# A change to a kernel

A Trainium2 kernel in raw Bass. Each change is traced through the code before it is run; then its result is given, and at the end why.

## The inputs

From the reference program:

~~~python
D_MODEL = 2048
BATCH = 1
SEQ = 256
DEPTH = 1
DEC_BATCH = 8
DEC_SEQ = 8
PAST_LEN = 2048
PAGE_SIZE = 128
ATT_HEADS = 8
HEAD_DIM = 128
D_ATT = ATT_HEADS * HEAD_DIM
D_CONV = D_MODEL - D_ATT
CONV_WIDTH = 3
DIL_PAIRS = ((128, 1), (512, 4), (2048, 16))
ATT_WINDOW = max(w for w, _ in DIL_PAIRS)
BAND_BLOCK = 128
ROPE_THETA = 10000.0
PEER_HEADS = 8
N_SUBKEYS = 128
N_EXPERTS = N_SUBKEYS * N_SUBKEYS
PEER_KEY_DIM = 256
PEER_TOPK = 16
PEER_TOKEN_BLOCK = 128
PLE_DIM = 256
DEEPNORM_ALPHA = (2.0 * DEPTH) ** 0.25
DEEPNORM_BETA = (8.0 * DEPTH) ** -0.25
LN_EPS = 1e-5
kernel_name = "hymba_dilated_conv_peer_decoder_step"
_drawn_inputs = setup_inputs
def setup_inputs(seed: int = 0) -> dict:
    key = jax.random.key(seed)
    ks = jax.random.split(key, 24)
    nrm = lambda k, shape, s: jax.random.normal(k, shape, jnp.float32) * s
    n_buf = min(ATT_WINDOW, PAST_LEN)
    d_in = 3 * D_ATT + 3 * D_CONV
    return {
        "x_prompt": nrm(ks[0], (BATCH, SEQ, D_MODEL), 1.0),
        "x_sample": nrm(ks[1], (DEC_BATCH, DEC_SEQ, D_MODEL), 1.0),
        "state_attn_k": nrm(ks[2], (DEPTH, DEC_BATCH, n_buf, ATT_HEADS, HEAD_DIM), 1.0),
        "state_attn_v": nrm(ks[3], (DEPTH, DEC_BATCH, n_buf, ATT_HEADS, HEAD_DIM), 1.0),
        "state_conv": nrm(ks[4], (DEPTH, DEC_BATCH, CONV_WIDTH - 1, D_CONV), 1.0),
        "p_prompt": nrm(ks[5], (DEPTH, BATCH, SEQ, PLE_DIM), 1.0),
        "p_sample": nrm(ks[6], (DEPTH, DEC_BATCH, DEC_SEQ, PLE_DIM), 1.0),
        "w_in": nrm(ks[7], (DEPTH, D_MODEL, d_in), D_MODEL ** -0.5),
        "w_conv": nrm(ks[8], (DEPTH, CONV_WIDTH, D_CONV), CONV_WIDTH ** -0.5),
        "w_out": nrm(ks[9], (DEPTH, D_MODEL, D_MODEL), D_MODEL ** -0.5 * DEEPNORM_BETA),
        "ln1_g": 1.0 + nrm(ks[10], (DEPTH, D_MODEL), 0.01),
        "ln1_b": nrm(ks[11], (DEPTH, D_MODEL), 0.01),
        "peer_wq": nrm(ks[12], (DEPTH, D_MODEL, PEER_HEADS * PEER_KEY_DIM), D_MODEL ** -0.5),
        "peer_subkeys": nrm(ks[13], (DEPTH, 2, N_SUBKEYS, PEER_KEY_DIM // 2), (PEER_KEY_DIM // 2) ** -0.5),
        "peer_u": nrm(ks[14], (DEPTH, N_EXPERTS, D_MODEL), D_MODEL ** -0.5),
        "peer_v": nrm(ks[15], (DEPTH, N_EXPERTS, D_MODEL), DEEPNORM_BETA),
        "ln2_g": 1.0 + nrm(ks[16], (DEPTH, D_MODEL), 0.01),
        "ln2_b": nrm(ks[17], (DEPTH, D_MODEL), 0.01),
        "ple_gate": nrm(ks[18], (DEPTH, D_MODEL, D_MODEL), D_MODEL ** -0.5),
        "ple_proj": nrm(ks[19], (DEPTH, PLE_DIM, D_MODEL), PLE_DIM ** -0.5),
    }
def setup_inputs(seed=0):
    import zlib
    import numpy as np
    out = dict(_drawn_inputs(seed))
    spreads = {}
    factors = {}
    for name, (base, spread) in spreads.items():
        noise = np.random.default_rng([zlib.crc32(name.encode()), seed]).standard_normal(out[name].shape)
        drawn = base * np.exp(spread * noise) if base else spread * noise
        out[name] = __import__('jax').numpy.asarray(drawn.astype(out[name].dtype))
    for name, factor in factors.items():
        out[name] = (out[name] * factor).astype(out[name].dtype)
    return out
~~~

## The kernel

This version passes the check below. Parts that the changes do not touch are left out, as marked.

~~~python
import concourse.bass as bass
from concourse import mybir
from contextlib import ExitStack
D = 2048
HEADS, DH = 8, 128
DA = HEADS * DH
DC = D - DA
TP, NB, NS = 256, 8, 8
TS = NB * NS
N = TS + TP
PAST = 2048
KT = D // 128
SCALE = float(DH) ** -0.5
ALPHA = 2.0 ** 0.25
EPS = 1e-5
TILES = [(0, TS), (TS, 128), (TS + 128, 128)]
PH, NK, TOPK = 8, 128, 16
NF = 2 * PH
# ... lines 19 to 27 left out
PARTS, OLD_P = 5, 3
KV_AT = (96, 112, 120, 48, 56, 64, 144)
KVS = len(KV_AT)
GAP = (1, 0, 1, 1, 0, 1, 1, 1)
SCOLS = GA * RA + TS + GB * RB
# ... lines 33 to 39 stand in the diff
VEC_ROWS = [(1, j) for j in range(PAIRS) if j not in PE_ROWS] + [(2, j) for j in range(PAIRS)]
R1, NPE = PAIRS - len(PE_ROWS), len(PE_ROWS)
# ... lines 42 to 47 stand in the diff
T_MID = [(t, g, g + (4 if t else 0)) for t in range(3) for g in range(4)]
OUT_BANKS = ((0, 1, 4, 5), (2, 3, 6, 7))
T_LAST = [(t, g, OUT_BANKS[t // 2][g]) for t in range(3) for g in range(4)]
BUILD_BANKS = (2, 3, 6, 7)
SCORES = [(t, g, 4 * (g % 2) + t - 1) for g in range(4) for t in (1, 2)] + [(0, g, g) for g in range(2)]
T_ROUNDS = [(T_ALL, 8), (T_MID, 4), (T_LAST, 4)]
def decoder_step(nc, x_p, x_s, st_k, st_v, k_parts, v_parts, st_c, p_p, p_s, w_in, w_conv, w_out, ln1_g, ln1_b,
# ... lines 55 to 64 left out
    KB = 1024
# ... lines 66 to 83 left out
    def at(name, shape, dt, off):
        used.append(name)
        return nc.alloc_sbuf_tensor_at(name, shape, dt, offset=BASE + off)
    raw = at("w_raw", [128, 2, KP, CW], f32, 0)
    whi = at("w_hi", [128, 2, KP, CW], f32r, 16 * KB)
    wlo = at("w_lo", [128, 2, KP, CW], f32r, 32 * KB)
    zrows = at("conv_rows_out", [2 + 2 * NB, DC], f32, 72 * KB + 8 * ZW * 4)
    sc0 = at("decode_peer_scores", [128, NF // 2, NK], f32, 40 * KB)
    cand0 = at("decode_candidates", [128, PH, TOPK, TOPK], f32, 64 * KB)
    hot0 = at("decode_one_hot", [128, PH, TOPK, TOPK], f32, 72 * KB)
    qkv_p = at("qkv_prompt", [128, 2, 3 * DA], f32, 48 * KB)
    ubuf = at("conv_u", [128, 8, ZW], f32, 72 * KB)
    zbuf = at("conv_z", [128, 8, ZW], f32, 72 * KB + 8 * ZW * 4)
    crow = at("conv_state_rows", [2 * NB, DC], f32, 72 * KB)
    kv = [at(f"cache_part{i}", [128, 2 * DA], f32, a * KB) for i, a in enumerate(KV_AT)]
    ln1 = at("ln1_gain_bias", [128, 2, D], f32, 48 * KB)
    qpt = at("peer_queries", [128, NF, N], f32, 64 * KB)
    gm = at("gate_matrix", [128, 2 * 128, NK], f32, 0)
    plew = at("ple_weights", [128, 2, D], f32, 0)
    ples = at("ple_out_early", [128, 3, D], f32, 16 * KB)
# ... lines 104 to 119 left out
    xt = at("x_tokens", [128, 3, D], f32, 128 * KB)
# ... lines 121 to 131 left out
    ring = [at(f"expert_rows{i}", [128, D], f32, (152 if i < DSLOT else 96 - 24) * KB + i * 8 * KB) for i in range(NSLOT)]
    xd2 = at("decode_out_tokens", [128, D], f32, 152 * KB)
    xt2 = at("prompt_out_tokens", [128, 2, D], f32, 0)
# ... lines 135 to 140 stand in the diff
    esta = at("one_hot_second", [128, 2, EG, NK], f32, 180 * KB)
    emov_l = at("one_hot_first_late", [128, 2, EG, NK], f32, 184 * KB)
    esta_l = at("one_hot_second_late", [128, 2, EG, NK], f32, 188 * KB)
# ... lines 144 to 148 left out
    top = at("top_values", [128, NF, TOPK], f32, S0)
    topi = at("top_keys", [128, NF, TOPK], u32, S0 + 1 * KB)
    topf = at("top_keys_f", [128, NF, TOPK], f32, S0 + 2 * KB)
    ctop = at("cand_top", [128, PH, TOPK], f32, S0 + 3 * KB)
    cidx = at("cand_index", [128, PH, TOPK], u32, S0 + 3 * KB + 512)
    cint = at("cand_rank_int", [128, 2, PH, TOPK], u32, S0 + 4 * KB)
    cflt = at("cand_rank", [128, 2, PH, TOPK], f32, S0 + 5 * KB)
    esel = at("expert_part", [128, 2, PH, TOPK], f32, S0 + 6 * KB)
    DECODE_SEL = (sc0[:, :, :], top, topi, topf, ctop, cidx, cint, cflt, esel, cand0, hot0)
    psc1 = at("first_peer_scores", [128, 2, 4, NK], f32, 56 * KB)
    psc2 = at("second_peer_scores", [128, 4, 4, NK], f32, 84 * KB)
    ctop_p = at("prompt_cand_top", [128, 2, PH, TOPK], f32, 92 * KB)
    esel_p = at("prompt_expert_part", [128, 2, 2, PH, TOPK], f32, 93 * KB)
    C0 = 48 * KB
    cand_c = at("chunk_candidates", [128, 2, TOPK, TOPK], f32, C0)
    hot_c = at("chunk_one_hot", [128, 2, TOPK, TOPK], f32, C0 + 2 * KB)
    top_c = at("chunk_top_values", [128, 4, TOPK], f32, C0 + 4 * KB)
    topi_c = at("chunk_top_keys", [128, 4, TOPK], u32, C0 + 4 * KB + 256)
    topf_c = at("chunk_top_keys_f", [128, 4, TOPK], f32, C0 + 4 * KB + 512)
    cidx_c = at("chunk_cand_index", [128, 2, TOPK], u32, C0 + 4 * KB + 768)
    cint_c = at("chunk_cand_rank_int", [128, 2, 2, TOPK], u32, C0 + 5 * KB)
# ... lines 170 to 177 stand in the diff
    off = [M0]
    def small(name, shape, dt, size):
        n = size
        for s in shape[1:]:
            n *= s
        t = at(name, shape, dt, off[0])
        off[0] += (n + 31) // 32 * 32
        return t
    ident = small("identity", [128, 128], f32, 4)
    subT = small("subkeys_T", [128, 2, NK], f32, 4)
    iota = small("iota", [128, NK], f32, 4)
    mx = small("row_max", [128, 4], f32, 4)
# ... lines 190 to 205 left out
    mc_add = small("new_mask_add", [128, NB, TS], bf16, 2)
    mc_mul = small("new_mask_mul", [128, NB, TS], bf16, 2)
    qpad = small("q_padded", [128, HEADS, 32], f32, 4)
    osb = small("decode_out", [128, 2 * DH], f32, 4)
    assert BASE + off[0] <= 229344, off[0]
    off[0] = shared
    idx_p = small("experts", [128, 2, PAIRS], u32, 4)
    idx_d = small("experts_decode", [128, 64], u32, 4)
# ... lines 214 to 220 stand in the diff
    subn = at("subkeys_rows", [128, 2, 128], f32, 76 * KB + 512)
    ctx = ExitStack()
    with ctx:
        PS = ctx.enter_context(nc.psum_tensor("psum", [128, 8, 512], f32))
        sem = lambda name: ctx.enter_context(nc.semaphore(name))
# ... lines 226 to 230 left out
        tp_done, th_ready, tl_ready = sem("transposed"), sem("t_hi_ready"), sem("t_lo_ready")
        dec_T = sem("decode_T_spread")
        small_T, small_ok = sem("small_transposed"), sem("small_copied")
        dstep = sem("dve_step")
# ... lines 235 to 247 left out
        att_ok, att_hi, att_lo, conv_lo = sem("attention_done"), sem("attention_hi"), sem("attention_lo"), sem("conv_lo_ready")
        var_ok, std_ok = sem("ln_var_ready"), sem("ln_std_ready")
        ln_ok = sem("ln_done")
        ln1_in, ln2_in = sem("ln1_in"), sem("ln2_in")
        sc_psum, sc_ok = sem("scores_psum"), sem("scores_copied")
        ch_ok = sem("chunk_selected")
        g_sub, g_exp = sem("gate_logits"), sem("gate_exp")
        u_in = [sem(f"row_slot{i}_in") for i in range(NSLOT)]
        d_in = [sem(f"decode_row_slot{i}_in") for i in range(DSLOT)]
        p_in = [sem(f"transposed_row_slot{i}_in") for i in range(2)]
        pt_ps, pt_ok, pd_mm, pd_rd = (sem("row_block_T_psum"), sem("row_block_T_copied"), sem("row_products"),
                                      sem("row_dots_read"))
        idx_ok, u_free, d_free = sem("experts_known"), sem("prompt_row_done"), sem("decode_row_done")
# ... lines 261 to 270 stand in the diff
        vl_d, vd_used = sem("v_lo_dve"), sem("v_piece_used")
        y_rd = sem("prompt_sums_read")
        y_zero = sem("decode_sums_zeroed")
        dots, gelu_ok = sem("dots_ready"), sem("gelu_ready")
        pack_rd, pack_in = sem("pack_ready"), sem("packed_in")
# ... lines 276 to 282 left out
        def T_part(use, t, g, low):
            k4, (c0, r) = slice(4 * g, 4 * g + 4), TILES[t]
            if t == 0 and use != 1:
                return (dec2 if use == 2 else dec)[:, k4, TS * low:TS * (low + 1)]
            if use == 2:
                return (thi2, tlo2)[low][:, k4, c0 - TS:c0 - TS + r]
            return (thi, tlo)[low][:, k4, c0:c0 + r]
# ... lines 290 to 322 stand in the diff
        GELU_AT = 114
# ... lines 324 to 327 left out
        def _(sp):
            copied = [0]
            def copies(count):
                n = (PAST - NS) * DA // 128
                for _ in range(count):
                    i = copied[0]
                    copied[0] += 1
                    src, dst = ((kst, oks), (vst, ovs))[i // 8 % 2]
# ... lines 336 to 347 left out
            sp.dma_start(ident[:, :], c_ident).then_inc(xd_in, 16)
            sp.dma_start(xt[0:TS, 0, :], xs_v).then_inc(xd_in, 16)
            load_piece(w_in, 0, 0, 0)
            sp.dma_start(xt[:, 1:3, :], xp_v).then_inc(x_in, 16)
# ... lines 352 to 354 left out
            for dst, src in ((cosb, c_cos), (sinb, c_sin), (mp_add, c_mp_add), (mp_mul, c_mp_mul),
                             (ms_add, c_ms_add), (ms_mul, c_ms_mul), (mc_add, c_mc_add),
                             (mc_mul, c_mc_mul), (iota, c_iota)):
                sp.dma_start(dst[...], src).then_inc(c2_in, 16)
# ... lines 359 to 363 left out
            def load_part(n):
# ... lines 365 to 367 left out
                src = k_parts[b * PARTS + i] if i < PARTS else v_parts[b * PARTS + i - PARTS]
                sp.dma_start(kv[n % KVS][:, :], src).then_inc(kv_in[n % KVS], 16)
# ... lines 370 to 417 left out
            sp.dma_start(xt[:, 1:3, :], xp_v).then_inc(x_in, 16)
            sp.dma_start(xt[0:TS, 0, :], xs_v).then_inc(x_in, 16)
# ... lines 420 to 428 left out
            for c in range(4):
# ... lines 430 to 435 stand in the diff
            sp.dma_start(pnat[:, 1:3, :], pp_v).then_inc(ple_in, 16)
# ... lines 437 to 441 left out
            for m in range(PIECES):
# ... lines 443 to 446 left out
                if m == 3:
                    sp.wait_ge(ab_mm, GROUPS)
# ... lines 449 to 458 left out
            sp.wait_ge(al_ok, NK)
# ... lines 460 to 523 left out
        def _(act):
# ... lines 525 to 534 left out
            def transposed_hi(use, first=0, last=12):
                for n in range(first, last):
                    t, g, bank = T_ROUNDS[use][0][n]
# ... lines 538 to 602 left out
            for i in range(2):
                A(dec[:, 4 * i:4 * i + 4, 0:TS], att[:, 4 * i:4 * i + 4, 0:TS], ACT.Copy)
                A(thi[:, 4 * i:4 * i + 4, TS:N], att[:, 4 * i:4 * i + 4, TS:N], ACT.Copy).then_inc(att_hi, 1)
            next_hi()
            act.wait_ge(conv_m, 1)
            A(thi[:, 8:16, TS:N], ubuf[:, :, 0:TP], ACT.Copy).then_inc(conv_hi, 1)
            for b in range(NB):
                A(dec[:, 8:16, b * NS:(b + 1) * NS], ubuf[:, :, Z0 + 10 * b:Z0 + 10 * b + NS], ACT.Copy).then_inc(conv_hi, 1)
# ... lines 611 to 621 left out
            def score_copy(n):
                act.wait_ge(sc_psum, n + 1)
                t, g, bank = SCORES[n]
# ... lines 625 to 627 left out
                A(dst.rearrange("p a c -> p (a c)"), PS[:, bank, :], ACT.Copy).then_inc(sc_ok, 1)
# ... lines 629 to 645 left out
            def gate_exp(n, t):
# ... lines 647 to 678 stand in the diff
                    m.then_inc(act_step, 1)
                    links[0] += 1
                    act.wait_ge(act_step, links[0])
                    v = emov[:, g % 2, :, :].rearrange("p a c -> p (a c)")
                    A(v, v, ACT.Relu, bias=1.0, scale=-1.0).then_inc(act_step, 1)
# ... lines 684 to 690 stand in the diff
                A(gm[:, EG * g:EG * g + EG, :].rearrange("p a c -> p (a c)"), PS[:, build_bank(g), :], ACT.Copy).then_inc(ev_a, 1)
            def ple_T_copy(t):
                c0, r = TILES[t]
                act.wait_ge(pT_psum, t + 1)
                A(pT[:, :, c0:c0 + r], PS[:, 6 + t % 2, 0:256].rearrange("p (a c) -> p a c", a=2)[:, :, 0:r], ACT.Copy).then_inc(pT_ok, 1)
            def ple_copy(n):
                c, t = divmod(n, 3)
                r = TILES[t][1]
# ... lines 699 to 705 stand in the diff
                    if q == 0 and i > 0:
                        act.wait_ge(pd_mm, i)
                    dst = (tokT if i < 0 else rowT)[:, 4 * q:4 * q + 4, :]
                    A(dst.rearrange("p a c -> p (a c)"), PS[:, 4 + q % 2, :], ACT.Copy).then_inc(pt_ok, 1)
# ... lines 710 to 714 left out
            for i in range(NPE):
# ... lines 716 to 720 left out
                if i == 8:
# ... lines 722 to 728 stand in the diff
            act.wait_ge(aT_ok, 1)
            act.wait_ge(ple_out, 32)
            one_hots(0)
            for g in range(GROUPS // 2):
# ... lines 733 to 758 stand in the diff
                    A(ghs[:, k % ST, :], gm[:, :, k], ACT.Copy).then_inc(ah_ok, 1)
# ... lines 760 to 762 left out
                if m == 0:
                    act.wait_ge(u_free, len(VEC_ROWS))
                A(vhi[m % HS][:, :], vrl[m % RL][:, :], ACT.Copy).then_inc(vh_ok, 1)
# ... lines 766 to 773 left out
            def sigmoids(c, bank):
# ... lines 775 to 777 left out
                A(gsig[0:TS, 0, :], PS[0:TS, bank, :], ACT.Copy).then_inc(gsum_a, 1)
# ... lines 779 to 788 left out
        def _(dve):
            V = nc.vector
            step = [0]
            def link(ins, base=None):
                step[0] += 1
                ins.then_inc(dstep, 1)
                dve.wait_ge(dstep, step[0] if base is None else base + step[0])
            def transposed_lo(use, first=0, last=12):
                for n in range(first, last):
                    t, g, bank = T_ROUNDS[use][0][n]
                    c0, r = TILES[t]
# ... lines 800 to 803 left out
            def prompt_out(h):
                dve.wait_ge(s_pv, h + 1)
                V.tensor_scalar(att[:, h, TS:N], PS[:, 4 + h % 2, 0:TP], 1.0, None, ALU.mult).then_inc(s_po, 1)
# ... lines 807 to 816 left out
            def rope(t):
                r = TILES[t][1]
                hd = 2 * HEADS
                src = (qkv_s[:, 0:2 * DA] if t == 0 else qkv_p[:, t - 1, 0:2 * DA]).rearrange("p (h d) -> p h d", h=hd)
# ... lines 821 to 1058 left out
            def top_candidates(sel, r, h1):
                h0 = 0
                _, top, topi, topf, ctop, cidx, _, _, _, cand, _ = sel
# ... lines 1062 to 1077 left out
            def top_ranks(sel, r, h1):
                h0 = 0
                _, _, _, _, ctop, cidx, cint, cflt, _, cand, _ = sel
# ... lines 1081 to 1090 left out
            def top_select(sel, r, h1, q):
                h0 = 0
                _, _, _, topf, _, _, _, cflt, esel, _, hot = sel
                full = [r, h1 - h0, TOPK, TOPK]
                fv = topf[0:r, 2 * h0:2 * h1, :].rearrange("p (h q) k -> p h q k", q=2)
                hv = hot[0:r, h0:h1, :, :]
                link(V.tensor_tensor(hv, cflt[0:r, q, h0:h1, :].unsqueeze(3).broadcast_to(full),
                                     iota[0:r, 0:TOPK].unsqueeze(1).unsqueeze(1).broadcast_to(full), ALU.is_equal))
                link(V.tensor_tensor(hv, hv, fv[:, :, q, :].unsqueeze(2).broadcast_to(full), ALU.mult))
                link(V.tensor_reduce(esel[0:r, q, h0:h1, :], hv, AX, ALU.add))
            def experts(n, t):
                hn = PH // 2 if t == 0 else PH
                tops, parts = head_values(t)
                g = gates[:, t, 0:hn * TOPK].rearrange("p (h k) -> p h k", h=hn)
                V.tensor_tensor(g, tops[:, 0:hn, :], tops[:, 0:hn, 0:1].broadcast_to([128, hn, TOPK]),
                                ALU.subtract).then_inc(g_sub, 1)
                e1, e2 = (parts[:, q, 0:hn, :].rearrange("p h k -> p (h k)") for q in range(2))
                if t != 1:
                    o = idx_d[:, :] if t == 0 else idx_p[:, t - 1, :]
                    link(V.scalar_tensor_tensor(out=o, in0=e1, scalar=float(NK), in1=e2, op0=ALU.mult, op1=ALU.add))
                if t == 2:
                    V.memset(mx[:, 0:1], 0.0).then_inc(idx_ok, 1)
                if t > 0:
                    V.memset(mx[:, 1:2], 0.0).then_inc(e_ok, 1)
            def gate_sums(n, t):
                hn = PH // 2 if t == 0 else PH
                g = gates[:, t, 0:hn * TOPK].rearrange("p (h k) -> p h k", h=hn)
                dve.wait_ge(g_exp, n + 1)
                sums = ctop if t == 0 else esum
                link(V.tensor_reduce(sums[:, 0:hn, 0], g, AX, ALU.add))
                link(V.reciprocal(sums[:, 0:hn, 1], sums[:, 0:hn, 0]))
                link(V.tensor_tensor(g, g, sums[:, 0:hn, 1:2].broadcast_to([128, hn, TOPK]), ALU.mult))
            def select(t, c):
                dve.wait_ge(sc_ok, 2 * c + t)
# ... lines 1125 to 1131 left out
                if t == 1:
                    V.memset(mx[:, 2:3], 0.0).then_inc(ch_ok, 1)
                    e1, e2 = (esel_p[:, 0, q, 2 * c:2 * c + 2, :].rearrange("p h k -> p (h k)") for q in range(2))
                    V.scalar_tensor_tensor(out=idx_p[:, 0, 2 * TOPK * c:2 * TOPK * (c + 1)], in0=e1, scalar=float(NK), in1=e2,
                                           op0=ALU.mult, op1=ALU.add).then_inc(idx_ok, 1)
# ... lines 1137 to 1141 left out
            select(2, 2)
            def prompt_dot(t, j):
# ... lines 1144 to 1150 stand in the diff
                dve.wait_ge(pd_mm, i + 1)
                if i > 0:
# ... lines 1153 to 1184 stand in the diff
                    if t == 1 and j % 6 == 0 and 1 <= j // 6 <= NPE:
# ... lines 1186 to 1208 stand in the diff
                if i < 64:
                    if i == 0:
                        dve.wait_ge(pack_in, 16)
                    V.scalar_tensor_tensor(out=g, in0=g, scalar=1.0, in1=ydec, op0=ALU.mult, op1=ALU.mult,
# ... lines 1213 to 1219 stand in the diff
                    dve.wait_ge(d_free, i)
                    V.scalar_tensor_tensor(out=ydec, in0=g, scalar=hdot[:, 0, i - 64:i - 63], in1=ydec,
                                           op0=ALU.mult, op1=ALU.add).then_inc(d_free, 1)
                if i == 63:
                    dve.wait_ge(d_free, 64)
                    V.memset(mx[:, 3:4], 0.0).then_inc(dots, 1)
            def moments(t, parts):
# ... lines 1227 to 1234 left out
            def centre(n, t, parts):
# ... lines 1236 to 1244 left out
                if t == 1:
                    V.memset(mx[:, 0:1], 0.0).then_inc(y_rd, 1)
            def finish(t):
                r = TILES[t][1]
                x = out_tile(t)
                V.scalar_tensor_tensor(out=x, in0=x, scalar=std[0:r, 1:2], in1=ln2[0:r, 1, :],
                                       op0=ALU.mult, op1=ALU.add).then_inc(ln_ok, 1)
            def decode_sums():
# ... lines 1253 to 1255 left out
                V.memset(mx[:, 2:3], 0.0).then_inc(xd_ok, 1)
# ... lines 1257 to 1262 left out
            for m in range(PIECES):
                k = m // 2
                if m % 2 == 0:
                    dve.wait_ge(ah_ok, k + 1)
                    V.tensor_tensor(gls[:, k % ST, :], gm[:, :, k], ghs[:, k % ST, :].bitcast(f32), ALU.subtract).then_inc(al_ok, 1)
# ... lines 1268 to 1302 left out
        def _(pe):
            MM, TR = nc.tensor.matmul, nc.tensor.transpose
            def transposes(use, first=0, last=12):
                plan, again = T_ROUNDS[use]
                for n in range(first, last):
                    t, g, bank = plan[n]
# ... lines 1309 to 1311 left out
                    for j in range(4):
                        src = out_tile(t) if use == 2 else xt[0:r, t, :]
# ... lines 1314 to 1510 left out
            pe.wait_ge(tl_ready, 24)
# ... lines 1512 to 1517 stand in the diff
                        m = MM(PS[64 * half:64 * half + r, bank, j * 128:(j + 1) * 128], qpt[:, f, c0:c0 + r],
                               subT[:, f % 2, :], start=True, stop=True)
                m.then_inc(sc_psum, 1)
            for c in range(4):
                pe.wait_ge(acc_free, 15 + c)
                if c >= 2:
                    pe.wait_ge(sc_ok, 2 * c - 2)
# ... lines 1525 to 1533 left out
            pe.wait_ge(sc_ok, 10)
            def part_transposes(n):
# ... lines 1536 to 1567 stand in the diff
                    m = MM(PS[:, build_bank(g), j * NK:(j + 1) * NK], seconds(g)[:, j, :], firsts(g)[:, j, :], start=True, stop=True)
                m.then_inc(ab_mm, 1)
            def row_block_T(i, q):
                if q >= 2:
                    pe.wait_ge(pt_ok, 4 * i + q + 3)
                if i < 0:
                    src = xt[:, 1, :]
                else:
                    src = prow[i % 2][:, :]
# ... lines 1577 to 1602 left out
            for n in range(12):
                c, t = divmod(n, 3)
                c0, r = TILES[t]
# ... lines 1606 to 1627 left out
            weight_transposes(0)
            pe.wait_ge(eT_ok, 2)
            pe.wait_ge(x_sc, 1)
            add_tokens(1, range(4)).then_inc(x_acc, 1)
            pe.wait_ge(aT_ok, 1)
            for g in range(GROUPS // 2):
                build(g)
# ... lines 1635 to 1651 stand in the diff
                    pe.wait_ge(al_ok, k + 1)
                pe.wait_ge(vl_d, m + 1)
                for t in range(2):
                    tc = slice(t * 128, (t + 1) * 128)
                    for c in range(2):
                        cc = slice(c * CW, (c + 1) * CW)
                        i = split_mm(PS[:, 4 * h + 2 * t + c, :], (ghs[:, k % ST, tc], gls[:, k % ST, tc]),
                                     (vhi[m % HS][:, cc], vlo[m % RL][:, cc]), False, k == NK - 1)
# ... lines 1660 to 1678 left out
def _rope_tables():
    import numpy as np
    half = DH // 2
# ... lines 1682 to 1756 left out
~~~

## The check

Each version is built for the chip and then run in the instruction-level simulator with its race detector on. The run must end, and the outputs must be finite and agree with the reference within bounds. A version can fail by a data race, a semaphore race, a deadlock, NaN or inf, wrong values, a read of memory that it has not written, or a refusal by the build. The simulator fills memory that was never written with NaN and refuses most reads of bytes that still belong to an earlier tile. The race detector takes semaphore waits and drains, with what follows from them, as order. Queue order serves between TensorE's matmuls and transposes, except in the row-tile case below; on another engine it does not order a compute instruction's write after an earlier compute instruction's read, whatever the distance. It also counts as data races, when nothing orders them, two engines on one PSUM bank and 32-partition quadrant, reads included; two matmuls from different row tiles of one tiling mode into one bank and quadrant; and two Pool instructions in which different Q7 cores both read or both write the same 16 partitions, the cores being counted from each operand's start partition. A wait on an engine's compute instruction covers its earlier compute instructions. Most reads of SBUF or PSUM bytes last written under another tensor's name are refused, padding included.

## Change 1, to the kernel above

~~~diff
--- before.py
+++ after.py
@@ -33,7 +33,7 @@
 ZW = 2 + TP + NB * (2 + NS)
 Z0 = 2 + TP
 IN_CHUNKS = (0, 1, 2, 3, 4, 5, 6, 7, 10, 11, 8, 9)
-NSLOT = 7
+NSLOT = 6
 DSLOT = 3
 PAIRS = PH * TOPK
 PE_ROWS = tuple(7 * i + 1 for i in range(18))
@@ -42,6 +42,7 @@
 HALF = D // 2
 EG = 4
 GROUPS = 2 * 128 // EG
+OPEN = GROUPS * 3 // 4
 PIECES = 2 * NK
 RL, HS, ST = 5, 3, 3
 T_ALL = [(t, g, (4 * t + g) % 8) for t in range(3) for g in range(4)]
@@ -135,6 +136,7 @@
     prow = [at(f"transposed_expert_rows{i}", [128, D], f32, a * KB) for i, a in enumerate((72, 184))]
     rowT = at("expert_rows_T", [128, KT, 128], f32, 176 * KB)
     tokT = at("prompt_tokens_T", [128, KT, 128], f32, 64 * KB)
+    xb = at("second_half_tokens", [128, D], f32, 120 * KB)
     diag = at("dot_diagonal", [128, 128], f32, 80 * KB)
     esum = at("gate_sums", [128, PH, 2], f32, 54 * KB)
     emov = at("one_hot_first_gated", [128, 2, EG, NK], f32, 176 * KB)
@@ -170,8 +172,12 @@
     cflt_c = at("chunk_cand_rank", [128, 2, 2, TOPK], f32, C0 + 5 * KB + 256)
     def chunk_sel(t, c):
         hs = slice(2 * c, 2 * c + 2)
-        return (psc1[:, c % 2, :, :] if t == 1 else psc2[:, c, :, :], top_c, topi_c, topf_c, ctop_p[:, t - 1, hs, :], cidx_c, cint_c, cflt_c,
-                esel_p[:, t - 1, :, hs, :], cand_c, hot_c)
+        if t == 1:
+            return (psc1[:, c % 2, :, :], top_c, topi_c, topf_c, ctop_p[:, 0, hs, :], cidx_c, cint_c, cflt_c,
+                    esel_p[:, 0, :, hs, :], cand_c, hot_c)
+        tops = ctop_p[:, 1, :, :].rearrange("p (a c) k -> p a c k", a=2)[:, :, c, :]
+        parts = esel_p[:, 1, :, :, :].rearrange("p q (a c) k -> p q a c k", a=2)[:, :, :, c, :]
+        return (psc2[:, c, :, :], top_c, topi_c, topf_c, tops, cidx_c, cint_c, cflt_c, parts, cand_c, hot_c)
     def head_values(t):
         return (ctop, esel) if t == 0 else (ctop_p[:, t - 1, :, :], esel_p[:, t - 1, :, :, :])
     M0 = 192 * KB
@@ -214,7 +220,7 @@
     gates = small("gates", [128, 3, 128], f32, 4)
     hdot = small("dots", [128, 3, 128], f32, 4)
     eT = small("expert_parts_T", [128, 2, 2, 128], f32, 4)
-    aT = small("expert_weights_T", [128, 128], f32, 4)
+    aT = small("expert_weights_T", [128, 2, 128], f32, 4)
     ghs = small("gate_matrix_hi", [128, ST, 2 * 128], f32r, 4)
     gls = small("gate_matrix_lo", [128, ST, 2 * 128], f32r, 4)
     assert BASE + off[0] <= 229344, off[0]
@@ -261,10 +267,11 @@
         e_ok, eT_ps, eT_ok = sem("expert_parts_ready"), sem("expert_parts_T"), sem("expert_parts_T_copied")
         a_ok, aT_ps, aT_ok = sem("weights_ready"), sem("weights_T"), sem("weights_T_copied")
         em_ok, es_a, es_d = sem("one_hot_first_ready"), sem("one_hot_second_act"), sem("one_hot_second_dve")
-        es_e, em_a = sem("one_hot_second_early"), sem("one_hot_first_act")
-        ab_mm, ev_a, ev_d = sem("gate_matrix_psum"), sem("gate_matrix_act"), sem("gate_matrix_dve")
+        em_a = sem("one_hot_first_act")
+        ab_mm, ev_a = sem("gate_matrix_psum"), sem("gate_matrix_act")
         act_step = sem("act_step")
         x_sc, x_acc = sem("x_scaled"), sem("x_in_sums")
+        xb_in, xa_in = sem("second_half_twice"), sem("first_half_twice")
         ple_out, ple_back = sem("ple_written"), sem("ple_read_back")
         v_raw = [sem(f"v_slot{i}_in") for i in range(RL)]
         ah_ok, al_ok, vh_ok = sem("gate_hi_ready"), sem("gate_lo_ready"), sem("v_hi_ready")
@@ -290,33 +297,22 @@
         slot_of = lambda n: (n + DSLOT) % NSLOT
         W_MAIN, W_GATE = (raw, whi, wlo), (graw, ghi, glo)
         ydec = xt[:, 0, :]
-        early = lambda g: GROUPS // 2 <= g < GROUPS * 3 // 4
-        by_dve = lambda g: g >= GROUPS * 3 // 4 and g % 4 == 3
-        deep = lambda g: g >= GROUPS // 2
+        deep = lambda g: g >= OPEN
+        first_act = lambda g: not deep(g)
+        second_act = lambda g: g < OPEN + 4 or g % 2 == 0
         def firsts(g):
             return (emov_l if deep(g) and g % 4 > 1 else emov)[:, g % 2, :, :]
         def seconds(g):
-            if early(g):
-                return gm[:, EG * g:EG * g + EG, :]
             return (esta_l if deep(g) and g % 4 > 1 else esta)[:, g % 2, :, :]
         def hots_free(g):
-            if g >= GROUPS // 2 + 4:
-                return g - 3
-            return GROUPS // 2 if deep(g) else g - 1
+            return g - 3 if g >= OPEN + 4 else OPEN if g >= OPEN + 2 else g - 1
         out_tile = lambda t: xd2[0:TS, :] if t == 0 else xt2[:, t - 1, :]
         def build_bank(g):
-            return BUILD_BANKS[g % 4] if g < GROUPS // 2 else BUILD_BANKS[g % 2]
-        def hots_act(g):
-            return sum(not by_dve(x) and not early(x) for x in range(g + 1))
-        def builds_act(g):
-            return sum(not by_dve(x) for x in range(g + 1))
-        def builds_dve(g):
-            return sum(by_dve(x) for x in range(g + 1))
-        first_act = lambda g: g < GROUPS // 2
-        def firsts_act(g):
-            return sum(first_act(x) for x in range(g + 1))
-        def firsts_dve(g):
-            return sum(not first_act(x) for x in range(g + 1))
+            return BUILD_BANKS[g % 2 if deep(g) else g % 4]
+        def seconds_act(g):
+            return sum(second_act(x) for x in range(g + 1))
+        def seconds_dve(g):
+            return sum(not second_act(x) for x in range(g + 1))
         U_AT = {(7 * i) // 4: i for i in range(64)}
         W_AT = {118 + (15 * i) // 8: 64 + i for i in range(64)}
         DECODE_AT = {**U_AT, **W_AT}
@@ -430,6 +426,11 @@
                 load_chunk(wq, c, 64 + c * PPC, 2 if c == 0 else 0, (2, 1, 2, 1))
             sp.wait_ge(ln_ok, 3)
             sp.dma_start(xt[TS:128, 0, :], xt[0:TS, 0, :]).then_inc(pack_in, 16)
+            for h in range(2):
+                sp.dma_start(xb[64 * h:64 * h + 64, :], xt[64:128, 2, :]).then_inc(xb_in, 16)
+            sp.wait_ge(tp_done, 24)
+            sp.wait_ge(xb_in, 32)
+            sp.dma_start(xt[64:128, 2, :], xt[0:64, 2, :]).then_inc(xa_in, 16)
             sp.wait_ge(w_lo_ready, 80)
             sp.dma_start(plew[:, :, :], wple_v).then_inc(ple_in, 16)
             sp.wait_ge(w_used, 80)
@@ -647,32 +648,35 @@
                 w = PAIRS // 2 if t == 0 else PAIRS
                 act.wait_ge(g_sub, n + 1)
                 A(gates[:, t, 0:w], gates[:, t, 0:w], ACT.Exp).then_inc(g_exp, 1)
-            def dots_gelu(n, t, w):
+            def dots_gelu(n, t, c0, w):
                 act.wait_ge(dots, n + 1)
-                A(hdot[:, t, 0:w], hdot[:, t, 0:w], ACT.Gelu).then_inc(gelu_ok, 1)
+                A(hdot[:, t, c0:c0 + w], hdot[:, t, c0:c0 + w], ACT.Gelu).then_inc(gelu_ok, 1)
             def parts_copy(n):
                 act.wait_ge(eT_ps, n + 1)
                 A(eT[:, n, :, :].rearrange("p a c -> p (a c)"), PS[:, n, 0:256], ACT.Copy).then_inc(eT_ok, 1)
             def weights_copy(n):
                 act.wait_ge(aT_ps, n + 1)
-                A(aT[:, :], PS[:, 2 + n, 0:128], ACT.Copy).then_inc(aT_ok, 1)
+                if n == 0:
+                    A(aT[:, 0, :], PS[:, 2, 0:128], ACT.Copy).then_inc(aT_ok, 1)
+                else:
+                    A(aT[:, 1, 64 * (n - 1):64 * n], PS[:, (3, 6)[n - 1], 0:64], ACT.Copy).then_inc(aT_ok, 1)
             links = [0]
             def one_hots(g):
                 n, c0 = g // (GROUPS // 2), EG * (g % (GROUPS // 2))
-                if early(g):
-                    act.wait_ge(pack_rd, 1)
-                elif g >= 2:
+                if g >= 2:
                     act.wait_ge(ab_mm, hots_free(g))
                 else:
                     act.wait_ge(u_free, R1)
                     act.wait_ge(pd_mm, NPE)
+                if g == OPEN + 2:
+                    act.wait_ge(pack_rd, 1)
                 for j in range(EG):
                     m = A(seconds(g)[:, j, :], iota[:, :], ACT.Abs, bias=eT[:, n, 1, c0 + j:c0 + j + 1], scale=-1.0)
                 m.then_inc(act_step, 1)
                 links[0] += 1
                 act.wait_ge(act_step, links[0])
                 v = seconds(g).rearrange("p a c -> p (a c)")
-                A(v, v, ACT.Relu, bias=1.0, scale=-1.0).then_inc(es_e if early(g) else es_a, 1)
+                A(v, v, ACT.Relu, bias=1.0, scale=-1.0).then_inc(es_a, 1)
                 if first_act(g):
                     for j in range(EG):
                         m = A(emov[:, g % 2, j, :], iota[:, :], ACT.Abs, bias=eT[:, n, 0, c0 + j:c0 + j + 1], scale=-1.0)
@@ -684,7 +688,7 @@
                     links[0] += 1
                     act.wait_ge(act_step, links[0])
                     for j in range(EG):
-                        m = A(emov[:, g % 2, j, :], emov[:, g % 2, j, :], ACT.Copy, scale=aT[:, c0 + j:c0 + j + 1])
+                        m = A(emov[:, g % 2, j, :], emov[:, g % 2, j, :], ACT.Copy, scale=aT[:, n, c0 + j:c0 + j + 1])
                     m.then_inc(em_a, 1)
             def build_copy(g):
                 act.wait_ge(ab_mm, g + 1)
@@ -699,7 +703,12 @@
                 act.wait_ge(ple_ps, n + 1)
                 A(ples[0:r, t, c * CW:(c + 1) * CW], PS[0:r, 6 + n % 2, :], ACT.Copy).then_inc(ple_ok, 1)
             def scale_tokens(t):
-                A(xt[:, t, :], xt[:, t, :], ACT.Copy, scale=ALPHA).then_inc(x_sc, 1)
+                if t == 1:
+                    A(xt[:, 1, :], xt[:, 1, :], ACT.Copy, scale=ALPHA).then_inc(x_sc, 1)
+                    return
+                act.wait_ge(xb_in, 32)
+                A(xt[0:64, 2, :], xt[0:64, 2, :], ACT.Copy, scale=ALPHA)
+                A(xt[64:128, 2, :], xb[64:128, :], ACT.Copy, scale=ALPHA).then_inc(x_sc, 1)
             def row_T_copies(i):
                 for q in range(4):
                     act.wait_ge(pt_ps, 4 * i + q + 5)
@@ -722,7 +731,7 @@
                     gate_exp(1, 2)
                 if i == 11:
                     parts_copy(1)
-            dots_gelu(0, 1, 128)
+            dots_gelu(0, 1, 0, 128)
             act.wait_ge(eT_ok, 2)
             weights_copy(0)
             scale_tokens(1)
@@ -733,26 +742,31 @@
                 if g + 1 < GROUPS // 2:
                     one_hots(g + 1)
                 build_copy(g)
-                if g == 12:
+                if g == GROUPS // 2 - 4:
                     gate_exp(2, 0)
-                if g >= GROUPS // 4 * 3 // 2:
-                    for x in range(2):
-                        one_hots(GROUPS // 2 + 2 * (g - GROUPS // 4 * 3 // 2) + x)
-            dots_gelu(1, 2, 128)
+                    dots_gelu(1, 2, 0, 64)
+            scale_tokens(2)
             weights_copy(1)
-            scale_tokens(2)
-            for g in range(GROUPS // 2, GROUPS):
-                if g + 3 < GROUPS and not by_dve(g + 3) and not early(g + 3):
-                    one_hots(g + 3)
-                if not by_dve(g):
-                    build_copy(g)
-            act.wait_ge(ev_a, builds_act(GROUPS - 1))
-            act.wait_ge(ev_d, builds_dve(GROUPS - 1))
+            act.wait_ge(aT_ok, 2)
+            one_hots(GROUPS // 2)
+            for g in range(GROUPS // 2, OPEN):
+                if g + 1 < OPEN:
+                    one_hots(g + 1)
+                build_copy(g)
+            for g in range(OPEN, OPEN + 4):
+                one_hots(g)
+            dots_gelu(2, 2, 64, 64)
+            weights_copy(2)
+            for g in range(OPEN, GROUPS):
+                build_copy(g)
+                if g + 4 < GROUPS and second_act(g + 4):
+                    one_hots(g + 4)
+            act.wait_ge(ev_a, GROUPS)
             act.wait_ge(pack_rd, 1)
             for m in range(PIECES):
                 k = m // 2
                 if m == GELU_AT:
-                    dots_gelu(2, 0, 64)
+                    dots_gelu(3, 0, 0, 64)
                 if m % 2 == 0:
                     if k >= ST:
                         act.wait_ge(vd_used, 2 * (k - ST) + 2)
@@ -1144,7 +1158,10 @@
                 n = VEC_ROWS.index((t, j))
                 g = ring[slot_of(n)][:, :]
                 dve.wait_ge(u_in[slot_of(n)], 16 * (n // NSLOT + 1))
-                V.scalar_tensor_tensor(out=g, in0=g, scalar=1.0, in1=xt[:, t, :], op0=ALU.mult, op1=ALU.mult,
+                if (t, j) == (2, 0):
+                    dve.wait_ge(xa_in, 16)
+                tokens = xb[:, :] if t == 2 and j >= 64 else xt[:, t, :]
+                V.scalar_tensor_tensor(out=g, in0=g, scalar=1.0, in1=tokens, op0=ALU.mult, op1=ALU.mult,
                                        accum_out=hdot[:, t, j:j + 1]).then_inc(u_free, 1)
             def pe_dot(i):
                 j = PE_ROWS[i]
@@ -1153,32 +1170,29 @@
                     dve.wait_ge(pd_rd, i)
                 V.scalar_tensor_tensor(out=diag[:, :], in0=PS[:, 2 + i % 2, 0:128], scalar=1.0, in1=ident[:, :], op0=ALU.mult,
                                        op1=ALU.mult, accum_out=hdot[:, 1, j:j + 1]).then_inc(pd_rd, 1)
-            def weigh(n, t, w):
+            def weigh(n, t, c0, w):
                 dve.wait_ge(gelu_ok, n + 1)
-                link(V.tensor_tensor(hdot[:, t, 0:w], hdot[:, t, 0:w], gates[:, t, 0:w], ALU.mult))
+                link(V.tensor_tensor(hdot[:, t, c0:c0 + w], hdot[:, t, c0:c0 + w], gates[:, t, c0:c0 + w], ALU.mult))
                 V.memset(mx[:, 2:3], 0.0).then_inc(a_ok, 1)
             def one_hots(g):
-                n, c0 = g // (GROUPS // 2), EG * (g % (GROUPS // 2))
-                dve.wait_ge(aT_ok, n + 1)
+                c0 = EG * (g - GROUPS // 2)
+                dve.wait_ge(aT_ok, 3)
                 dve.wait_ge(ab_mm, hots_free(g))
                 for j in range(EG):
                     c = c0 + j
-                    m = V.tensor_scalar(firsts(g)[:, j, :], iota[:, :], eT[:, n, 0, c:c + 1], aT[:, c:c + 1], ALU.is_equal, ALU.mult)
+                    m = V.tensor_scalar(firsts(g)[:, j, :], iota[:, :], eT[:, 1, 0, c:c + 1], aT[:, 1, c:c + 1], ALU.is_equal, ALU.mult)
                 m.then_inc(em_ok, 1)
-                if by_dve(g):
-                    for j in range(EG):
-                        m = V.tensor_scalar(seconds(g)[:, j, :], iota[:, :], eT[:, n, 1, c0 + j:c0 + j + 1], None, ALU.is_equal)
-                    m.then_inc(es_d, 1)
-            def build_copy(g):
-                dve.wait_ge(ab_mm, g + 1)
-                V.tensor_scalar(gm[:, EG * g:EG * g + EG, :].rearrange("p a c -> p (a c)"), PS[:, build_bank(g), :], 1.0, None,
-                                ALU.mult).then_inc(ev_d, 1)
+                if not second_act(g):
+                    V.tensor_tensor(seconds(g), iota[:, :].unsqueeze(1).broadcast_to([128, EG, NK]),
+                                    eT[:, 1, 1, c0:c0 + EG].unsqueeze(2).broadcast_to([128, EG, NK]),
+                                    ALU.is_equal).then_inc(es_d, 1)
             decode_sel = (DECODE_SEL, 128, PH // 2)
             after_dot = {1: {8: lambda: select(1, 3), 16: lambda: experts(0, 1), 24: lambda: gate_sums(0, 1),
                              32: lambda: select(2, 3), 44: lambda: experts(1, 2), 56: lambda: gate_sums(1, 2)},
                          2: {8: lambda: top_keys(*decode_sel), 16: lambda: top_keys_rest(*decode_sel),
                              24: lambda: top_candidates(*decode_sel), 32: lambda: top_ranks(*decode_sel),
-                             40: lambda: top_select(*decode_sel, 0), 48: lambda: top_select(*decode_sel, 1)}}
+                             40: lambda: top_select(*decode_sel, 0), 48: lambda: top_select(*decode_sel, 1),
+                             54: lambda: experts(2, 0), 72: lambda: weigh(1, 2, 0, 64), 80: lambda: gate_sums(2, 0)}}
             for t in (1, 2):
                 for j, row in enumerate(r for r in VEC_ROWS if r[0] == t):
                     prompt_dot(*row)
@@ -1186,23 +1200,21 @@
                         pe_dot(j // 6 - 1)
                     if j in after_dot[t]:
                         after_dot[t][j]()
-                    if t == 2 and j == 64:
-                        experts(2, 0)
-                        gate_sums(2, 0)
+                    if t == 2 and j == 80:
                         V.memset(mx[:, 1:2], 0.0).then_inc(pack_rd, 1)
+                    if t == 2 and j == 63:
+                        dve.wait_ge(u_free, R1 + 64)
+                        V.memset(mx[:, 3:4], 0.0).then_inc(dots, 1)
                     if t == 2 and j == 0:
                         dve.wait_ge(sc_ok, 10)
                     if t == 2 and j == 4:
-                        weigh(0, 1, 128)
+                        weigh(0, 1, 0, 128)
                 dve.wait_ge(u_free, R1 if t == 1 else len(VEC_ROWS))
                 dve.wait_ge(pd_rd, NPE)
                 V.memset(mx[:, 3:4], 0.0).then_inc(dots, 1)
-            weigh(1, 2, 128)
-            for g in range(GROUPS // 2, GROUPS + 3):
-                if g < GROUPS:
-                    one_hots(g)
-                if g - 3 >= GROUPS // 2 and by_dve(g - 3):
-                    build_copy(g - 3)
+            weigh(2, 2, 64, 64)
+            for g in range(OPEN, GROUPS):
+                one_hots(g)
             def decode_op(i):
                 g = ring[i % DSLOT][:, :]
                 dve.wait_ge(d_in[i % DSLOT], 16 * (i // DSLOT + 1))
@@ -1213,7 +1225,7 @@
                                            accum_out=hdot[:, 0, i:i + 1]).then_inc(d_free, 1)
                 else:
                     if i == 64:
-                        weigh(2, 0, 64)
+                        weigh(3, 0, 0, 64)
                         V.tensor_scalar(ydec[0:TS, :], ydec[0:TS, :], ALPHA, None, ALU.mult)
                         V.memset(ydec[TS:128, :], 0.0).then_inc(y_zero, 1)
                         dve.wait_ge(y_zero, 1)
@@ -1512,6 +1524,14 @@
             def peer_scores(n):
                 t, g, bank = SCORES[n]
                 c0, r = TILES[t]
+                if t == 2:
+                    for half in range(2):
+                        for j in range(4):
+                            f, x0 = 4 * g + 2 * half + j % 2, c0 + 64 * (j // 2)
+                            m = MM(PS[64 * half:64 * half + 64, bank, j * 128:(j + 1) * 128], qpt[:, f, x0:x0 + 64],
+                                   subT[:, j % 2, :], start=True, stop=True)
+                    m.then_inc(sc_psum, 1)
+                    return
                 for half in range(2 if t == 0 else 1):
                     for j in range(4):
                         f = 4 * g + j + 8 * half
@@ -1536,32 +1556,41 @@
                 pe.wait_ge(e_ok, n + 1)
                 src = head_values(n + 1)[1]
                 for q in range(2):
-                    m = TR(PS[:, n, q * 128:(q + 1) * 128], src[:, q, :, :].rearrange("p h k -> p (h k)"), ident[:, :])
+                    if n == 0:
+                        m = TR(PS[:, 0, q * 128:(q + 1) * 128], src[:, q, :, :].rearrange("p h k -> p (h k)"), ident[:, :])
+                        continue
+                    for a in range(2):
+                        for half in range(2):
+                            c0 = q * 128 + a * 64
+                            m = MM(PS[64 * half:64 * half + 64, 1, c0:c0 + 64],
+                                   src[:, q, 4 * a:4 * a + 4, :].rearrange("p h k -> p (h k)"),
+                                   ident[:, 64 * half:64 * half + 64], start=True, stop=True)
                 m.then_inc(eT_ps, 1)
             def weight_transposes(n):
                 pe.wait_ge(a_ok, n + 1)
-                TR(PS[:, 2 + n, 0:128], hdot[:, n + 1, :], ident[:, :]).then_inc(aT_ps, 1)
+                if n == 0:
+                    TR(PS[:, 2, 0:128], hdot[:, 1, :], ident[:, :]).then_inc(aT_ps, 1)
+                    return
+                for half in range(2):
+                    m = MM(PS[64 * half:64 * half + 64, (3, 6)[n - 1], 0:64], hdot[:, 2, 64 * (n - 1):64 * n],
+                           ident[:, 64 * half:64 * half + 64], start=True, stop=True)
+                m.then_inc(aT_ps, 1)
             def evacuated(g):
-                if by_dve(g):
-                    pe.wait_ge(ev_d, builds_dve(g))
-                else:
-                    pe.wait_ge(ev_a, builds_act(g))
+                pe.wait_ge(ev_a, g + 1)
             def add_tokens(t, cs):
                 for c in cs:
                     m = MM(PS[:, OUT_BANKS[t - 1][c], :], ident[:, :], xt[:, t, c * CW:(c + 1) * CW], start=True, stop=False)
                 return m
             def build(g):
                 if first_act(g):
-                    pe.wait_ge(em_a, firsts_act(g))
+                    pe.wait_ge(em_a, g + 1)
                 else:
-                    pe.wait_ge(em_ok, firsts_dve(g))
-                if by_dve(g):
-                    pe.wait_ge(es_d, builds_dve(g))
-                elif early(g):
-                    pe.wait_ge(es_e, g - GROUPS // 2 + 1)
+                    pe.wait_ge(em_ok, g - OPEN + 1)
+                if second_act(g):
+                    pe.wait_ge(es_a, seconds_act(g))
                 else:
-                    pe.wait_ge(es_a, hots_act(g))
-                back = 4 if g < GROUPS // 2 + 2 else 2
+                    pe.wait_ge(es_d, seconds_dve(g))
+                back = 4 if g < OPEN + 2 else 2
                 if g >= back:
                     evacuated(g - back)
                 for j in range(EG):
@@ -1635,17 +1664,20 @@
             pe.wait_ge(ev_a, GROUPS // 2)
             weight_transposes(1)
             pe.wait_ge(aT_ok, 2)
-            for g in range(GROUPS // 2, GROUPS):
+            for g in range(GROUPS // 2, OPEN):
                 build(g)
-                if g == GROUPS // 2 + 3:
+            pe.wait_ge(ev_a, OPEN)
+            weight_transposes(2)
+            pe.wait_ge(aT_ok, 3)
+            for g in range(OPEN, GROUPS):
+                build(g)
+                if g == OPEN + 3:
                     pe.wait_ge(x_sc, 2)
                     add_tokens(2, (2, 3)).then_inc(x_acc, 1)
             for i in range(2):
                 evacuated(GROUPS - 2 + i)
                 a = add_tokens(2, (i,))
             a.then_inc(x_acc, 1)
-            pe.wait_ge(ev_a, builds_act(GROUPS - 1))
-            pe.wait_ge(ev_d, builds_dve(GROUPS - 1))
             for m in range(PIECES):
                 k, h = m // 2, m % 2
                 if h == 0:
~~~

### Trace

1. Hunks in order.
- `NSLOT` goes 7 to 6, and `OPEN = 48` is new.
- `xb` is new at 120 KB, 8 KB long.
- `chunk_sel` regroups the t = 2 heads.
- `aT` becomes [128, 2, 128].
- Semaphores `es_e` and `ev_d` go; `xb_in` and `xa_in` come.
- `deep`, `first_act`, `second_act`, `hots_free` and `build_bank` are redefined.
- SP swaps token halves between `xt[:, 2]` and `xb`.
- ACT: `dots_gelu` takes column ranges, `weights_copy` gets three stages, and `one_hots` loses the early path. `gate_exp(2, 0)` moves from g = 12 to g = 28. The build loops are rewritten.
- DVE: `prompt_dot` may read `xb`, `weigh` takes ranges, and `after_dot` gains entries at 54, 72 and 80. Its builds are removed.
- PE: t = 2 scores are split by halves, transposes become identity matmuls, and the loops split at 48.

2. Space. Ring slots 3 to 5 start at 72 + 8i, so 96, 104 and 112 KB, ending at 120. `xb` holds 120 to 128 KB and `xt` starts at 128, so the slots and `xb` are disjoint. `aT` grows by 512 bytes per partition. Part of the small area's tensors is in lines left out, so its total cannot be formed.

3. Token swap. `xb[0:64]` and `xb[64:128]` both come from `xt[64:128, 2]`. SP then waits `xb_in` 32 and `tp_done` 24 and copies `xt[0:64, 2]` into the upper half. Could a DVE dot read too early? `(2, 0)` waits `xa_in` 16, which follows `xb_in` 32 on SP, so both sources are whole. Whether anything older still holds 120 to 128 KB at `ln_ok` 3 lies in unseen lines.

4. `scale_tokens(2)` overwrites `xt[:, 2]` while DVE continues the t = 2 dots. It follows `dots_gelu(1, 2, 0, 64)`, waiting `dots` 2. DVE raises that at j = 63 after `u_free` reaches R1 + 64, so dots 0..63 are finished. Dots from 64 read `xb`, which ACT only reads. That suspicion ends at `dve.wait_ge(u_free, R1 + 64)`.

5. Score halves. For t = 2, partitions 0..63 take heads 4g, 4g+1 and partitions 64..127 take 4g+2, 4g+3, split into j//2 token halves. The outputs are 64 partitions at 0 and 64, which are legal. `parts` regroups heads as (a c), and chunk c takes heads c and 4+c. Thus columns for a = 0 carry the first 64 tokens' pairs, and a = 1 the second. The dots with `xt` for j < 64 and `xb` for j ≥ 64 match it: lower partitions of `xb` hold tokens 64..127, upper partitions likewise, and `xt` holds tokens 0..63 twice. The identity slices `ident[:, 64 * half:...]` transpose each half to partitions 0 or 64 and columns by half. The values are consistent.

6. Waiting cycle? ACT at g = 28 waits `g_sub` 3 (DVE j = 54) and `dots` 2 (j = 63). DVE at j = 72 waits `gelu_ok` 2, and at 80 `g_exp` 3, both issued at g = 28. ACT reaches g = 28 needing only PE builds, and PE needs only `em_a`, `es_a` and `ev_a`. At `OPEN + 2`, ACT waits `pack_rd` 1, raised at j = 80. No cycle is visible.

7. Deep groups: g = 48 waits `ab_mm` 47; 50 and 51 wait 48; 52 waits 49; 63 waits 60. Banks 2 and 3 alternate with back = 4 for 48 and 49, then 2. Bank 6 for `weight_transposes(2)` is used after `ev_a` 48, and `add_tokens(2, (2, 3))` takes banks 6 and 7 at g = 51, after `aT_ok` 3. These hold.

8. `gm` is at offset 0 and group g writes `gm[:, 4g:4g+4, :]`, 2 KB at 2g KB. Which live data lies below it while DVE runs its t = 2 dots?
- Groups 32..47 cover 64 to 96 KB: `cand0`, `hot0`, `psc2`, `esel_p`. They follow `gate_exp(2, 0)` and hence `g_sub` 3, after the j = 48 selection. Closed by that wait.
- Groups 0..31 cover 0 to 64 KB. `ples` (16 to 40 KB) is covered by `act.wait_ge(ple_out, 32)`. The chunk buffers from 48 KB and `esum` are used during t = 1, before `u_free` R1.
- `sc0` is at 40 KB, 8·128·4 = 4 KB: bytes 40960 to 45056. Group 20 starts at 80·128·4 = 40960, and group 21 ends at 45056. The overlap is exact.

9. Who uses `sc0` then? `DECODE_SEL` opens with it. DVE runs `top_keys(*decode_sel)` at t = 2, j = 8 and `top_keys_rest` at j = 16. Their bodies are left out, but the score tensor is their input by the tuple. ACT's `build_copy(20)` waits `ab_mm` 21. PE's `build(20)` waits `em_a` 21, `es_a` 21 and `ev_a` 17, all incremented by ACT. Before the loop, ACT waits `u_free` R1, `pd_mm` NPE, `eT_ok`, `aT_ok` 1 and `ple_out`. The latest DVE event there is `a_ok` 1, from `weigh(0, 1, 0, 128)` at j = 4, ahead of j = 8.

10. Was there an order before? `gate_exp(2, 0)` stood at g = 12, waiting `g_sub` 3 from `experts(2, 0)` after j = 64. That put group 20 after every decode selection, since a wait on a DVE instruction covers its earlier ones. At g = 28 the wait comes eight groups after group 20. ACT's and PE's loops are printed in full there, and no other semaphore ties them to DVE. In time DVE may well finish j = 16 first, which leaves values right, but the Trainium skill states that engines are unsynchronised apart from semaphores (Trainium Architecture — The Big Picture). The write of `gm` and the accesses of `sc0` are unordered.

11. Weighing. The token swap, half-wise transposes and the split of weights trace clean. The moved `gate_exp(2, 0)` drops the only order between DVE's `sc0` accesses and ACT's copies of groups 20 and 21. It holds on any schedule as a missing order, while wrong values would need ACT to be ahead. The forecast is a data race on SBUF bytes 40 to 44 KB. The main doubt is the unseen bodies of `top_keys` and `top_keys_rest`.

Verdict before the run: it fails with a data race (chance of passing: 13 in 100).

### Result

The version failed with a data race.

~~~text
RaceCondition: Single-core race (core 0)
WRITE(gate_matrix_69) without proper synchronization with prior op READ(decode_peer_scores_53) which is DVE instruction #984, but this WRITE is only synchronized with DVE instructions through #939.
Prior Instruction I-7555 : DVE MaxIndex wait:S[dve_step]>=293 out=[dt.uint32@top_keys_133_set+8:[[256, 128], [1, 8]]] in=[dt.float32@top_values_132_set+8:[[256, 128], [1, 8]], dt.float32@decode_peer_scores_53_set:[[1024, 128], [1, 128]]] 
Current Instruction I-4202 : ACT Activation wait:S[gate_matrix_psum]>=21 out=[dt.float32@gate_matrix_69_set+10240:[[32768, 128], [1, 512]]] in=[dt.float32@psum_set+1024:[[4096, 128], [1, 512]], 0, 1, 0] func=ActivationFunctionType.Copy  update:S[gate_matrix_act]++1
~~~

## Trying a fix

Steps 8 to 10 found this fault: the write at `gate_matrix` byte 10240 is group 20, after `S[gate_matrix_psum]>=21`, and DVE #984 still reads `decode_peer_scores` while ACT knows only #939. A possible repair is an ACT wait past `top_keys_rest`; `u_free` R1 + 18 is the first printed signal.

~~~diff
--- before.py
+++ after.py
@@ -742,4 +742,6 @@
                 if g + 1 < GROUPS // 2:
                     one_hots(g + 1)
+                if g == 20:
+                    act.wait_ge(u_free, R1 + 18)
                 build_copy(g)
                 if g == GROUPS // 2 - 4:
~~~

The dot at t = 2, j = 17 raises `u_free` to R1 + 18 after both key passes, and later selection steps discard the score tensor. Groups 20 and 21 then follow every `sc0` access. DVE needs nothing from group 20 to reach j = 17, so no cycle appears. The risks are a mid-stream semaphore wait, and another overlap in left-out lines, at 120 KB or in the small area; the `gate_exp(2, 0)` move stays. Chance of passing: 82 in 100.

The patched version passed the check.

The run bears out the wait: the patch cures the fault, and the patched version was not run on a chip. In the cause, "byte 10240" is false: the message counts float32 elements, so it is byte 40960. That `top_keys_rest` ends the score reads rests on its left-out body, though the later printed unpackings drop the scores. Given up is the overlap of ACT's work from group 20's copy on with DVE's work up to the end of its dot at j = 17.

## Why change 1 failed

The deciding rule is the Trainium skill's (Trainium Architecture — The Big Picture): engines run in parallel, and only semaphores order them. Before the change, `if g == 12:` with `gate_exp(2, 0)` put every decode selection ahead of group 20, and so protected `sc0` without naming it. A chip could overwrite scores still being read if ACT runs ahead (not run).

The trace in hindsight. The forecast was right. Steps 8 to 10 decided it: the 2 KB-per-group arithmetic, the last DVE event at j = 4, and the wait moved from g = 12 to g = 28.

A detail of step 5 is false: it calls 4g to 4g+3 heads, but they are the query indices `f`, two to a head, so partitions 0..63 take head 2g and partitions 64..127 take head 2g+1. Likewise the entries c and 4+c that chunk c takes are slots for the two token halves, not heads. Step 1 also lists `second_act` as redefined, but it stands only in added lines, so it is new. The forecast rests on neither.

Step 9 rested on the left-out bodies of `top_keys` and `top_keys_rest`; the reported `MaxIndex` shows that DVE reads the decode scores there late enough to matter. Steps 2 and 3 left the small-area total and the older contents of 120 to 128 KB open. The patched version keeps `xb` and the larger `aT` unchanged, so its pass closes both for this check.

To carry over. When a semaphore wait is moved later, compute the byte range of each write now ahead of it, and check whether another engine may still read or write those bytes, under any tensor's name, with no other wait between.
